# A change to a kernel

A Trainium2 kernel in Tile for eight cores. Each change is traced through the code before it is run; then its result is given, and at the end why.

## The inputs

From the reference program:

~~~python
D_MODEL = 1024
BATCH = 1
SEQ = 512
DEPTH = 1
CHUNK = 128
SGU_HEADS = 8
SGU_HEAD_DIM = D_MODEL // SGU_HEADS
SGU_WIDTH = SGU_HEADS * SGU_HEAD_DIM
POOL_WINDOWS = (2, 4, 8, 16)
POOL_GROUPS = len(POOL_WINDOWS)
POOL_WIDTH = D_MODEL
POOL_GROUP_DIM = POOL_WIDTH // POOL_GROUPS
N_BRANCHES = 2
SPLIT_SGU = 2 * SGU_WIDTH
SPLIT_POOL = SPLIT_SGU + POOL_WIDTH
IN_WIDTH = SPLIT_POOL + N_BRANCHES * D_MODEL
N_EXPERTS = 16
N_EXPERT_GROUPS = 4
EXPERTS_PER_GROUP = N_EXPERTS // N_EXPERT_GROUPS
TOP_K = 2
D_EXPERT = D_MODEL // 2
N_MOD = 6
EPS = 1e-6
kernel_name = 'hybrid_sgu_pool_grouped_moe_adaln'
_drawn_inputs = setup_float32
def setup_float32(seed: int = 0) -> dict:
    key = jax.random.key(0)
    ks = jax.random.split(key, 24)
    f32 = jnp.float32
    nrm = lambda k, shape, s: jax.random.normal(k, shape, f32) * s
    L, D = DEPTH, D_MODEL
    return {
        'x': nrm(ks[0], (BATCH, SEQ, D), 1.0),
        'c': nrm(ks[1], (BATCH, D), 1.0),
        'w_ada': nrm(ks[2], (L, D, N_MOD * D), 0.5 * D ** -0.5),
        'b_ada': nrm(ks[3], (L, N_MOD * D), 0.02),
        'norm_mix_g': 1.0 + nrm(ks[4], (L, D), 0.02),
        'w_in': nrm(ks[5], (L, D, IN_WIDTH), D ** -0.5),
        'v_norm_g': 1.0 + nrm(ks[6], (L, SGU_WIDTH), 0.02),
        'sgu_w': nrm(ks[7], (L, SGU_HEADS, CHUNK, CHUNK), CHUNK ** -0.5),
        'sgu_b': 1.0 + nrm(ks[8], (L, SGU_HEADS, CHUNK), 0.1),
        'pool_w': nrm(ks[9], (L, POOL_GROUPS, POOL_GROUP_DIM, POOL_GROUP_DIM), POOL_GROUP_DIM ** -0.5),
        'pool_scale': 1.0 + nrm(ks[10], (L, POOL_WIDTH), 0.1),
        'w_branch_a': nrm(ks[11], (L, SGU_WIDTH, D), SGU_WIDTH ** -0.5),
        'w_branch_b': nrm(ks[12], (L, POOL_WIDTH, D), POOL_WIDTH ** -0.5),
        'w_out': nrm(ks[13], (L, D, D), D ** -0.5),
        'norm_ffn_g': 1.0 + nrm(ks[14], (L, D), 0.02),
        'router_w': nrm(ks[15], (D, N_EXPERTS), D ** -0.5),
        'router_bias': nrm(ks[16], (N_EXPERTS,), 0.01),
        'w_exp_gate': nrm(ks[17], (L, N_EXPERTS, D, D_EXPERT), D ** -0.5),
        'w_exp_up': nrm(ks[18], (L, N_EXPERTS, D, D_EXPERT), D ** -0.5),
        'w_exp_down': nrm(ks[19], (L, N_EXPERTS, D_EXPERT, D), D_EXPERT ** -0.5),
        'final_norm_g': 1.0 + nrm(ks[20], (D,), 0.02),
    }
def setup_float32(seed=0):
    import zlib
    import numpy as np
    out = dict(_drawn_inputs(seed))
    spreads = {}
    factors = {'norm_mix_g': 6.159,
     'v_norm_g': 17.753,
     'final_norm_g': 8.116,
     'norm_ffn_g': 8.0,
     'router_bias': 4.248}
    for name, (base, spread) in spreads.items():
        noise = np.random.default_rng([zlib.crc32(name.encode()), seed]).standard_normal(out[name].shape)
        drawn = base * np.exp(spread * noise) if base else spread * noise
        out[name] = jnp.asarray(drawn.astype(out[name].dtype))
    for name, factor in factors.items():
        out[name] = (out[name] * factor).astype(out[name].dtype)
    return out
def setup_inputs():
    return {k: jnp.asarray(v).astype(jnp.bfloat16) for k, v in setup_float32(0).items()}
~~~

## The kernel

This version passes the check below. Parts that the changes do not touch are left out, as marked.

~~~python
import numpy as np
import ml_dtypes
from contextlib import ExitStack
import concourse.bass as bass
from concourse import mybir
AF = mybir.ActivationFunctionType
OP = mybir.AluOpType
AX = mybir.AxisListType
BF = mybir.dt.bfloat16
F32 = mybir.dt.float32
F16 = mybir.dt.float16
GROUP = [list(range(8))]
EPS = 1e-6
SYNC = mybir.DependencyInfo(mybir.DependencyClass.Sync, mybir.DependencyReason.DATA)
ALL = ("core_a", "core_b", "hbm")
QUAD = ("core_a", "core_b")
C = 160
NS = 4 * C
CX = 512 - C
NX = 4 * CX
TX = NX // 128
I32 = mybir.dt.int32
def input_shard_spec():
    return {
        "c": (None, ALL),
        "w_ada": (None, ALL, None),
# ... lines 27 to 32 left out
        "w_branch_a": (None, None, ALL),
        "w_branch_b": (None, None, ALL),
        "w_out": (None, None, ALL),
        "router_w": (ALL, None),
# ... lines 37 to 41 left out
def _const_tables():
# ... lines 43 to 46 left out
    before = (i[:, None] < i[None, :]).astype(np.float32)
    ones = np.ones((128, 128), np.float32)
    mats = np.concatenate([ident, causal_t, before, ones], axis=1).astype(bf)
    band = np.zeros((4, 128, 4, 128), np.float32)
    for g, w in enumerate((2, 4, 8, 16)):
        d = i[None, :] - i[:, None]
        inside = ((d >= 0) & (d < w)).astype(np.float32)
# ... lines 54 to 63 left out
    base = np.broadcast_to(np.tile(512 * np.arange(4) + 1, 4) / 128.0, (128, 16)).astype(np.float16)
# ... lines 65 to 72 left out
    pi_x = np.ascontiguousarray(beyond.reshape(TX, 128).T).astype(np.float32)
    return np.ascontiguousarray(np.concatenate(bits, axis=1)).view(bf), band, iota_x, pi_x
def kernel(tc, ins, outs):
    nc = tc.nc
    V, S, T, G = nc.vector, nc.scalar, nc.tensor, nc.gpsimd
# ... lines 78 to 84 left out
    sb = es.enter_context(tc.sbuf_pool(name="sb", bufs=1))
    wk = es.enter_context(tc.sbuf_pool(name="wk", bufs=2))
    pm = es.enter_context(tc.psum_pool(name="pm", bufs=8))
    def bank(shape=(128, 512), name="mm", dtype=F32):
        return pm.tile(list(shape), dtype, name=name, tag="mm")
    def after(dma, *insts):
        for i in insts:
            tc.add_manual_dep(dma.ins, i.ins.name, SYNC, reason="load order")
        return dma
    S.preload_act_table(AF.Gelu_apprx_tanh)
    cT = sb.tile([128, 1], BF, name="cT")
    nc.sync.dma_start(cT[:], ins["c"][0, :].rearrange("(p o) -> p o", o=1))
    wada = sb.tile([128, 6144], BF, name="wada", tag="wada")
    for m in range(2):
        nc.sync.dma_start(wada[:, m * 1024 : (m + 1) * 1024], ins["w_ada"][0, :, m * 1024 : (m + 1) * 1024])
    TS = NS // 128
    TW = 512 + NS + 16 + 64 + 2 * TS
    tab = sb.tile([128, TW], BF, name="tab")
    nc.sync.dma_start(tab[:, 0:128], tab_d[:, 0:128])
    ident, causal_t, before, ones = (tab[:, k * 128 : (k + 1) * 128] for k in range(4))
    iota = tab[:, 512 : 512 + NS].bitcast(F16)
    c_base = tab[:, 512 + NS : 528 + NS].bitcast(F16)
    small = tab[:, 528 + NS : TW].bitcast(F32)
    c_tie, c_low, c_pi = small[:, 0:16], small[:, 16:32], small[:, 32 : 32 + TS]
    x = sb.tile([128, 4, 1024], BF, name="x", tag="big0")
    def load_x(ch):
        return nc.sync.dma_start(x[:, ch, :], ins["x"][0, ch * 128 : (ch + 1) * 128, :])
    load_x(0)
    load_x(1)
    bmix = sb.tile([128, 2, 8], BF, name="bmix")
    nc.sync.dma_start(bmix[:], ins["b_ada"][0, 0:2048].rearrange("(m p j) -> p m j", m=2, j=8))
    gmix = sb.tile([128, 8], BF, name="gmix")
    nc.sync.dma_start(gmix[:], ins["norm_mix_g"][0, :].rearrange("(p j) -> p j", j=8))
    load_x(2)
    pid = nc.sync.partition_id()
    grp = pid // 2
    tpid = T.partition_id()
    tgrp = tpid // 2
    win_v = ins["w_in"][0, :, :].rearrange("(p j) e -> p j e", j=8)
    def win_tile(name, n):
        return sb.tile([128, 8, n], BF, name=name, tag=name)
    w_v, w_p, w_u, w_ga, w_gb = (
        win_tile(nm, n) for nm, n in (("w_v", 128), ("w_p", 128), ("w_u", 128), ("w_ga", 128), ("w_gb", 128))
    )
    hh8 = sb.tile([128, 8, 512], BF, name="hh8", tag="hh8")
    hl8 = sb.tile([128, 8, 512], F16, name="hl8", tag="hl8")
    hh = [hh8[:, j, :] for j in range(8)]
    hl = [hl8[:, j, :] for j in range(8)]
    band = sb.tile([128, 4, 128], BF, name="band")
    wpool = sb.tile([128, 2, 128], BF, name="wpool")
    rows2 = sb.tile([2, 128], BF, name="rows2")
    rows5 = sb.tile([5, 128], BF, name="rows5")
    sguw = sb.tile([128, 128], BF, name="sguw")
    sgub = sb.tile([128, 128], BF, name="sgub")
    wb, wa, wo = (sb.tile([128, 8, 128], BF, name=nm) for nm in ("wb", "wa", "wo"))
    rw = sb.tile([128, 16], BF, name="rw")
    rbias = sb.tile([128, 16], BF, name="rbias")
    fgrow = sb.tile([128, 128], BF, name="fgrow")
    paced = []
    def load(dst, src, *deps, q=nc.sync):
        paced.append(after(q.dma_start(dst, src), *deps, *paced[-3:-2]))
    def load_win(t, col, *deps):
        load(t[:], win_v[:, :, bass.ds(col, t.shape[2])], *deps)
    def load_kp(t, name, *deps):
        load(t[:], ins[name][0, :, :].rearrange("(p j) e -> p j e", j=8), *deps)
    wgu, wd = {}, {}
    def load_gate_up(e, *deps, tag=None, q=nc.sync):
        if tag:
            t = sb.tile([128, 2, 8, 256], BF, name=f"wgu{e}", tag=tag)
        else:
            t = r_p[:].rearrange("p r f -> p (r f)")[:, e * 4096 : (e + 1) * 4096]
            t = t.rearrange("p (i j f) -> p i j f", i=2, j=8)
        for i, nm in enumerate(("w_exp_gate", "w_exp_up")):
            load(t[:, i], ins[nm][0, e, :, :].rearrange("(p j) f -> p j f", j=8), *deps, q=q)
        wgu[e] = t
    def load_down(es_, tag, q=nc.sync):
        t = sb.tile([128, len(es_), 2, 1024], BF, name=f"wd{es_[0]}", tag=tag)
        for n, e in enumerate(es_):
            load(t[:, n], ins["w_exp_down"][0, e, :, :].rearrange("(a p) d -> p a d", p=128), q=q)
            wd[e] = t[:, n]
    def loads_1(dep):
        load_win(w_v, pid * 128 + 1024, dep)
        load_win(w_p, pid * 128 + 2048)
        load_win(w_u, pid * 128)
        load(tab[:, 128:], tab_d[:, 128:])
        nc.sync.dma_start(sguw[:], ins["sgu_w"][0, 0, :, :])
        nc.sync.dma_start(sgub[:], ins["sgu_b"][0, 0, :].partition_broadcast(128))
        nc.sync.dma_start(rows2[0:1, :], ins["v_norm_g"][:, :])
        nc.sync.dma_start(rows2[1:2, :], ins["pool_scale"][:, :])
        load(wada[:, 2048:4096], ins["w_ada"][0, :, 2048:4096])
        load(wada[:, 4096:6144], ins["w_ada"][0, :, 4096:6144])
        load(band[:], band_d[bass.ds(grp * 128, 128), :].rearrange("p (k q) -> p k q", k=4))
        nc.sync.dma_start(wpool[:], ins["pool_w"][0, 0, :, :].rearrange("(j p) e -> p j e", p=128))
        load_win(w_ga, pid * 128 + 3072)
        load_win(w_gb, pid * 128 + 4096)
        nc.sync.dma_start(rows5[0:1, :], ins["norm_ffn_g"][:, :])
        nc.sync.dma_start(
            rows5[1:5, :], ins["b_ada"][0, 2048:6144].rearrange("(m q) -> m q", m=4)[:, bass.ds(pid * 128, 128)]
        )
        load_kp(wa, "w_branch_a")
    def loads_2(dep):
        load_kp(wb, "w_branch_b", dep)
        load_kp(wo, "w_out")
        nc.sync.dma_start(rw[:], ins["router_w"][:, :])
        nc.sync.dma_start(rbias[:], ins["router_bias"][:].partition_broadcast(128))
        nc.sync.dma_start(fgrow[:], ins["final_norm_g"][:].partition_broadcast(128))
    r_mod = sb.tile([128, 8, 16], F32, name="r_mod")
    r_m2 = sb.tile([128, 8, 4], F32, name="r_m2")
    r_st = sb.tile([128, 8, 24], F32, name="r_st")
    r_ya = sb.tile([128, 8, 1024], BF, name="r_ya")
    r_yb = [sb.tile([128, 8, 512], BF, name=f"r_yb{i}") for i in range(2)]
    r_p = sb.tile([128, 8, 1024], BF, name="r_p")
    r_mg = [sb.tile([128, 8, 256], BF, name=f"r_mg{i}") for i in range(4)]
    r_sl = sb.tile([128, 8, 16], F32, name="r_sl")
    r_rt = sb.tile([128, 8, 68], F32, name="r_rt")
    r_x = sb.tile([128, 8, C], BF, name="r_x")
    r_y = sb.tile([128, 8, C], BF, name="r_y")
    r_o = [sb.tile([128, 8, 128], BF, name=f"r_o{i}") for i in range(4)]
    r_ss = sb.tile([128, 8, 4], F32, name="r_ss")
    class Exchange:
        def __init__(self, cc, tiles):
            self.cc, self.sem = cc, {id(t): s for t, s in zip(tiles, cc.sems)}
        def run(self, dst, src, **pattern):
            sem = self.sem[id(dst)]
            flat = dst[:].rearrange("p r f -> p (r f)") if "sizes" in pattern else dst[:]
            inc = self.cc.remote_dma_broadcast_einops(flat, src, remote_sem=sem, **pattern)
            self.cc.wait_inc(sem, inc, acquire=[dst[:]])
        def gather(self, dst, src):
            self.run(dst, src, repeat="R p f -> S p R f")
        def gather_pj(self, dst, src):
            self.run(dst, src, repeat="R (q j) f -> S (R q) (j f)", sizes={"j": 8})
        def alltoall(self, dst, src):
            self.run(dst, src, rearrange="R p (S d) -> S p R d")
        def alltoall_pj(self, dst, src):
            self.run(dst, src, rearrange="R (q j) (S f) -> S (R q) (j f)", sizes={"j": 8, "S": 8})
    arrive = [r_mod, r_m2, r_st, r_ya, *r_yb, r_p, *r_mg, r_sl, r_rt, r_x]
    E = mybir.EngineType
# ... lines 222 to 224 left out
    mhalf = sb.tile([128, 4], F32, name="mhalf")
    G.memset(mhalf[:], -0.5)
    ones32 = sb.tile([128, 128], F32, name="ones32")
    G.memset(ones32[:], 1.0)
    eps1 = sb.tile([128, 1], F32, name="eps1")
    G.memset(eps1[:], EPS)
    def rsqrt(dst, src, n):
        G.tensor_tensor(dst, src, mhalf[:, 0:n], OP.pow)
    def rsqrt_mean(dst, ssq, l):
        S.activation(l[:], ssq, AF.Ln, scale=1.0 / 1024, bias=eps1[:])
        S.activation(dst, l[:], AF.Exp, scale=-0.5)
    def lo16(ap):
        return ap.bitcast(F16)
    wz = sb.tile([128, 640], BF, name="wz")
    V.memset(wz[:], 0.0)
    cth = sb.tile([128, 1], F32, name="cth")
    S.activation(cth[:], cT[:], AF.Tanh, scale=0.5)
    cact = sb.tile([128, 1], F32, name="cact")
    V.scalar_tensor_tensor(cact[:], cth[:], 1.0, cT[:], OP.add, OP.mult)
    cact2 = sb.tile([128, 2], F16, name="cact2")
    V.tensor_scalar(cact2[:, 0:1], cact[:], 0.5, None, OP.mult)
    V.scalar_tensor_tensor(cact2[:, 1:2], cact[:], 0.5, cact2[:, 0:1], OP.mult, OP.subtract)
    def warm(n, *deps):
        ps = bank(name="warm") if n else None
        for i in range(n):
            mm = T.matmul(ps[:], wz[:, 0:128], wz[:, 128:640], start=True, stop=True)
            if i == 0:
                after(mm, *deps)
    ssx = sb.tile([128, 4], F32, name="ssx")
    junk = sb.tile([128, 1024], BF, name="junk", tag="f2")
    junk2 = sb.tile([128, 1024], BF, name="junk2", tag="ug")
    for ch in (0, 2):
        S.activation(junk[:], x[:, ch, :], AF.Square, accum_out=ssx[:, ch : ch + 1])
    warm(6)
    ps_md = bank((128, 16, 32), "ps_md")
    cact32 = cact2[:].unsqueeze(1).to_broadcast([128, 16, 2])
    for m in range(2):
        w = wada[:, m * 1024 : (m + 1) * 1024].rearrange("p (q j) -> p j q", j=8)
        for j in range(8):
            mm = T.matmul(ps_md[:, m * 8 + j, :], w[:, j, :], cact32, start=True, stop=True)
        if m == 0:
            after(load_x(3), mm)
            warm(1)
    mods = sb.tile([128, 16], F32, name="mods")
    got_mods = V.tensor_reduce(mods[:], ps_md[:, :, 0:2], axis=AX.X, op=OP.add)
    ex.gather(r_mod, mods[:])
    loads_1(got_mods)
    V.scalar_tensor_tensor(junk2[:], x[:, 1, :], 1.0, x[:, 1, :], OP.mult, OP.mult, accum_out=ssx[:, 1:2])
    xps = [bank((128, 2, 512), f"xps{i}", BF) for i in range(4)]
    for ch in range(4):
        warm((2, 0, 0, 0)[ch])
        for j in range(8):
            T.transpose(
                xps[j // 2][:, j % 2, ch * 128 : (ch + 1) * 128],
                x[:, ch, :].rearrange("t (p j) -> t j p", j=8)[:, j, :], ident,
            )
    mod1 = sb.tile([128, 16], F32, name="mod1")
    V.tensor_reduce(mod1[:], r_mod[:].rearrange("p r f -> p f r"), axis=AX.X, op=OP.add)
    V.tensor_tensor(mod1[:], mod1[:], bmix[:].rearrange("p m j -> p (m j)"), OP.add)
    amix = sb.tile([128, 8], F32, name="amix")
    V.scalar_tensor_tensor(amix[:], mod1[:, 8:16], 1.0, gmix[:], OP.add, OP.mult)
    sh2 = sb.tile([128, 8, 2], F16, name="sh2")
    V.tensor_copy(sh2[:, :, 0], mod1[:, 0:8])
    V.tensor_tensor(sh2[:, :, 1], mod1[:, 0:8], sh2[:, :, 0], OP.subtract)
    V.scalar_tensor_tensor(junk2[:], x[:, 3, :], 1.0, x[:, 3, :], OP.mult, OP.mult, accum_out=ssx[:, 3:4])
    msx = sb.tile([128, 4], F32, name="msx")
    rstdx = sb.tile([128, 4], F32, name="rstdx")
    rx = sb.tile([128, 2, 4], F32, name="rx")
    dgh = sb.tile([128, 4, 128], BF, name="dgh")
    dgl = sb.tile([128, 4, 128], F16, name="dgl")
    ps_v = bank(name="ps_v")
    vb = sb.tile([128, 128], F32, name="vb")
    ps_vb = bank((128, 128), "ps_vb")
    late = 4
    hk = sb.tile([128, 512], F32, name="hk", tag="f0")
    for n, k in enumerate((0, 2, late, 6, 1, 3, 5, 7)):
        ps = xps[k // 2][:, k % 2, :]
        if k == late:
            S.activation(hk[:], ps, AF.Copy, scale=amix[:, k : k + 1])
            continue
        S.activation(hh[k], ps, AF.Copy, scale=amix[:, k : k + 1])
        V.scalar_tensor_tensor(hl[k], ps, amix[:, k : k + 1], hh[k], OP.mult, OP.subtract)
        if n == 1:
            V.tensor_scalar(msx[:], ssx[:], 1.0 / 1024, EPS, OP.mult, OP.add)
            rsqrt(rstdx[:], msx[:], 4)
    G.tensor_copy(hh[late], hk[:])
    G.tensor_tensor(hl[late], hk[:], hh[late], OP.subtract)
    for kk in range(8):
        for i in range(2):
            T.matmul(
                ps_vb[:], sh2[:, kk, i : i + 1].to_broadcast([128, 128]), w_v[:, kk, :],
                start=(kk == 0 and i == 0), stop=(kk == 7 and i == 1),
            )
    for n, k in enumerate((0, 2, 6, 1, 3, 5, late, 7)):
        for i, h in enumerate((hh, hl)):
            for ch in range(4):
                c = slice(ch * 128, (ch + 1) * 128)
                T.matmul(
                    ps_v[:, c], h[k][:, c], w_v[:, k, :],
                    start=(n == 0 and i == 0 and ch == 0), stop=(n == 7 and i == 1), skip_group_check=True,
                )
    S.activation(vb[:], ps_vb[:], AF.Copy)
    dgv = [
        (t[:], ident.unsqueeze(1).to_broadcast([128, 4, 128]), rx[:, i, :].unsqueeze(2).to_broadcast([128, 4, 128]))
        for i, t in enumerate((dgh, dgl))
    ]
    rxh = sb.tile([128, 4], BF, name="rxh")
    G.tensor_copy(rxh[:], rstdx[:])
    G.tensor_copy(rx[:, 0, :], rxh[:])
    G.tensor_tensor(rx[:, 1, :], rstdx[:], rx[:, 0, :], OP.subtract)
    for o, a, b in dgv:
        G.tensor_tensor(o, a, b, OP.mult)
    ps_sc = bank((128, 3, 2), "ps_sc")
    def shift_col(n, w):
        for k in range(8):
            T.matmul(ps_sc[:, n, :], w[:, k, :], sh2[:, k, :], start=(k == 0), stop=(k == 7))
    shift_col(0, w_u)
    vpre = sb.tile([128, 4, 128], F32, name="vpre", tag="f0")
    vg = sb.tile([128, 4, 128], F32, name="vg", tag="vg")
    st = sb.tile([128, 24], F32, name="st")
    for ch in range(4):
        V.scalar_tensor_tensor(
            vpre[:, ch, :], ps_v[:, ch * 128 : (ch + 1) * 128], rstdx[:, ch : ch + 1], vb[:], OP.mult, OP.add
        )
        if ch % 2:
            S.activation(vg[:, ch - 1 : ch + 1, :], vpre[:, ch - 1 : ch + 1, :], AF.Gelu_apprx_tanh)
    for ch in range(4):
        got_st = V.bn_stats(st[:, ch * 6 : ch * 6 + 6], vg[:, ch, :])
    ex.gather(r_st, st[:])
    pTh = sb.tile([128, 4, 128], BF, name="pTh")
    pTl = sb.tile([128, 4, 128], F16, name="pTl")
    for ch in range(4):
        ps = bank((128, 128))
        for k in range(8):
            for i, h in enumerate((hh, hl)):
                T.matmul(
                    ps[:], h[k][:, ch * 128 : (ch + 1) * 128], w_p[:, k, :],
                    start=(k == 0 and i == 0), stop=(k == 7 and i == 1),
                )
        S.activation(pTh[:, ch, :], ps[:], AF.Copy, scale=rstdx[:, ch : ch + 1])
        V.scalar_tensor_tensor(pTl[:, ch, :], ps[:], rstdx[:, ch : ch + 1], pTh[:, ch, :], OP.mult, OP.subtract)
    def chan_major(w, ps=None, ks=range(8)):
        ps = ps or bank()
        for k in ks:
            for i, h in enumerate((hh, hl)):
                T.matmul(ps[:], w[:, k, :], h[k], start=(k == 0 and i == 0), stop=(k == 7 and i == 1))
        return ps
    ps_rr = bank()
    for i, t in enumerate((dgh, dgl)):
        T.matmul(ps_rr[:], ones, t[:].rearrange("p a b -> p (a b)"), start=(i == 0), stop=(i == 1))
    rrow = sb.tile([128, 512], F32, name="rrow", tag="rrow")
    S.activation(rrow[:], ps_rr[:], AF.Copy)
    ps_q = bank()
    for ch in range(4):
        if ch == 0:
            seq = [(pTh[:, 0, :], 0), (pTl[:, 0, :], 0), (pTh[:, 0, :], 1)]
        else:
            seq = [(t[:, ch - d, :], 2 + d) for d in range(2) for t in (pTh, pTl)]
        for i, (l, b) in enumerate(seq):
            T.matmul(
                ps_q[:, ch * 128 : (ch + 1) * 128], l, band[:, b, :], start=(i == 0), stop=(i == len(seq) - 1)
            )
    ps_u = chan_major(w_u)
    ps_t = bank((128, 648), "ps_t", BF)
    pw, prow2, prow5 = ps_t[:, 0:128], ps_t[:, 128:130], ps_t[:, 130:135]
    T.transpose(pw, sguw[:], ident)
    T.transpose(prow2, rows2[:], ident[0:2, 0:2])
    T.transpose(prow5, rows5[:], ident[0:5, 0:5])
    for ch in range(4):
        T.transpose(ps_t[:, 136 + ch * 128 : 264 + ch * 128], x[:, ch, bass.ds(tpid * 128, 128)], ident)
    ps_ga = chan_major(w_ga, ks=range(2))
    wsT = sb.tile([128, 128], BF, name="wsT")
    scol = sb.tile([128, 3], F32, name="scol")
    V.tensor_reduce(scol[:, 0:1], ps_sc[:, 0, :], axis=AX.X, op=OP.add)
    mv = sb.tile([128, 4, 2], F32, name="mv")
    for ch in range(4):
        V.bn_aggr(mv[:, ch, :], r_st[:, :, ch * 6 : ch * 6 + 6])
    vv = sb.tile([128, 4], F32, name="vv")
    V.tensor_scalar(vv[:], mv[:, :, 1], EPS, None, OP.add)
    rstdv = sb.tile([128, 4], F32, name="rstdv")
    rsqrt(rstdv[:], vv[:], 4)
    pq = sb.tile([128, 1024], BF, name="pq", tag="qh")
    S.activation(pq[:, 0:512], ps_q[:], AF.Copy)
    got_pq = V.tensor_tensor(lo16(pq[:, 512:1024]), ps_q[:], pq[:, 0:512], OP.subtract)
    ex.gather(r_p, pq[:])
    loads_2(got_pq)
    vn = sb.tile([128, 4, 128], F32, name="vn", tag="f0")
    vnh = sb.tile([128, 4, 128], BF, name="vnh")
    vnl = sb.tile([128, 4, 128], F16, name="vnl")
    for ch in range(4):
        V.tensor_scalar(vn[:, ch, :], vg[:, ch, :], mv[:, ch, 0:1], rstdv[:, ch : ch + 1], OP.subtract, OP.mult)
    S.activation(vnh[:], vn[:], AF.Copy)
    V.tensor_tensor(vnl[:], vn[:], vnh[:], OP.subtract)
    V.tensor_tensor(wsT[:], pw, causal_t, OP.mult)
    cols2 = sb.tile([128, 2], F32, name="cols2")
    V.tensor_copy(cols2[:], prow2)
    cols5 = sb.tile([128, 5], F32, name="cols5")
    V.tensor_copy(cols5[:], prow5)
    xT = sb.tile([128, 512], BF, name="xT")
    S.activation(xT[:], ps_t[:, 136:648], AF.Copy)
    vng, psc = cols2[:, 0:1], cols2[:, 1:2]
    upre = sb.tile([128, 512], F32, name="upre", tag="f1")
    V.tensor_tensor(upre[:], ps_u[:], rrow[:], OP.mult)
    ug = sb.tile([128, 512], F32, name="ug", tag="ug")
    S.activation(ug[:], upre[:], AF.Gelu_apprx_tanh, bias=scol[:, 0:1])
    ps_s = bank()
    for ch in range(4):
        o = ps_s[:, ch * 128 : (ch + 1) * 128]
        T.matmul(o, vnh[:, ch, :], wsT[:], start=True, stop=False)
        T.matmul(o, vnl[:, ch, :], wsT[:], start=False, stop=True)
    sg = sb.tile([128, 512], F32, name="sg", tag="f2")
    V.scalar_tensor_tensor(
        sg[:].rearrange("p (a b) -> p a b", a=4), ps_s[:].rearrange("p (a b) -> p a b", a=4), vng,
        sgub[:].unsqueeze(1).to_broadcast([128, 4, 128]), OP.mult, OP.add,
    )
    ya = sb.tile([128, 1024], BF, name="ya", tag="ya")
    for hf in range(2):
        c = slice(hf * 256, (hf + 1) * 256)
        V.tensor_tensor(sg[:, c], sg[:, c], ug[:, c], OP.mult)
        S.activation(ya[:, c], sg[:, c], AF.Copy)
    for hf in range(2):
        c = slice(hf * 256, (hf + 1) * 256)
        V.tensor_tensor(lo16(ya[:, hf * 256 + 512 : hf * 256 + 768]), sg[:, c], ya[:, c], OP.subtract)
    ex.gather_pj(r_ya, ya[:])
    shift_col(1, w_ga)
# ... lines 450 to 453 left out
    for s in range(8):
        for m in range(4):
            w0 = 2048 + m * 1024 + s * 128
            T.matmul(ps_m2[:, s, m, :], wada[:, w0 : w0 + 128], cact2[:], start=True, stop=True)
    mods2 = sb.tile([128, 32], F32, name="mods2")
    V.tensor_reduce(mods2[:], ps_m2[:].rearrange("p s m i -> p (s m) i"), axis=AX.X, op=OP.add)
# ... lines 460 to 462 left out
    for hf in range(2):
        ps = bank((128, 256))
        for a in range(2):
            own = r_p[:, bass.ds(tgrp * 2 + a, 1), :].rearrange("p o f -> p (o f)")
            for i in range(2):
                r = own[:, i * 512 + hf * 256 : i * 512 + (hf + 1) * 256]
                T.matmul(
                    ps[:], wpool[:, a, :], lo16(r) if i else r, start=(a == 0 and i == 0), stop=(a == 1 and i == 1)
                )
        yb = sb.tile([128, 512], BF, name=f"yb{hf}")
        S.activation(yb[:, 0:256], ps[:], AF.Copy, scale=psc)
        got_yb = V.scalar_tensor_tensor(lo16(yb[:, 256:512]), ps[:], psc, yb[:, 0:256], OP.mult, OP.subtract)
        ex.gather_pj(r_yb[hf], yb[:])
    def gate(n, ps):
        pre = sb.tile([128, 512], F32, name=f"gpre{n}", tag=f"f{n}")
        V.tensor_tensor(pre[:], ps[:], rrow[:], OP.mult)
        t = sb.tile([128, 512], F32, name=f"gate{n}")
        S.activation(t[:], pre[:], AF.Tanh, scale=0.5, bias=scol[:, n + 1 : n + 2])
        return t
    chan_major(w_ga, ps_ga, range(4, 8))
    ta = gate(0, ps_ga)
    ps_gb = chan_major(w_gb)
    mod = sb.tile([128, 4], F32, name="mod")
# ... lines 486 to 488 left out
    gmh = sb.tile([128, 1], F32, name="gmh")
    V.tensor_scalar(gmh[:], mod[:, 0:1], 0.5, None, OP.mult)
    gp = sb.tile([128, 1], F32, name="gp")
    V.scalar_tensor_tensor(gp[:], mod[:, 2:3], 1.0, gffn, OP.add, OP.mult)
    ident32 = sb.tile([128, 128], F32, name="ident32")
    G.tensor_copy(ident32[:], ident)
    rwg = sb.tile([128, 16], F32, name="rwg")
    rw32 = sb.tile([128, 16], F32, name="rw32")
    V.tensor_copy(rw32[:], rw[:])
    V.tensor_scalar(rwg[:], rw[:], gp[:], None, OP.mult)
    shb = sb.tile([128, 128], F32, name="shb")
    V.tensor_scalar(shb[:], ones, shf, None, OP.mult)
    b4 = rbias[:].rearrange("p (g e) -> p g e", g=4)
    pairb = sb.tile([128, 4, 6], F32, name="pairb")
    def pair_sums(dst, src, shape):
        V.tensor_tensor(dst[:, :, 0:2], src[:, :, 0::2], src[:, :, 1::2], OP.add)
        V.tensor_tensor(
            dst[:, :, 2:6].rearrange("p g (a b) -> p g a b", a=2),
            src[:, :, 0:2].unsqueeze(3).to_broadcast([128, shape, 2, 2]),
            src[:, :, 2:4].unsqueeze(2).to_broadcast([128, shape, 2, 2]), OP.add,
        )
    pair_sums(pairb[:], b4, 4)
    gfd = sb.tile([128, 128], BF, name="gfd")
    G.tensor_scalar(gfd[:], ident, gf, None, OP.mult)
    tb = gate(1, ps_gb)
    S.preload_act_table_set("natural_log_exp_and_others")
    m2 = sb.tile([128, 512], F32, name="m2", tag="f2")
    def branch_a(qt):
        c = slice(qt * 128, (qt + 1) * 128)
        ps_a = bank((128, 128))
        for k in range(8):
            for i in range(2):
                r = r_ya[:, k, i * 512 + qt * 128 : i * 512 + (qt + 1) * 128]
                T.matmul(ps_a[:], wa[:, k, :], lo16(r) if i else r, start=(k == 0 and i == 0), stop=(k == 7 and i == 1))
        V.scalar_tensor_tensor(m2[:, c], ta[:, c], 1.0, ps_a[:], OP.add, OP.mult)
    branch_a(0)
    for qt in range(4):
        if qt < 3:
            branch_a(qt + 1)
        c = slice(qt * 128, (qt + 1) * 128)
        ps_b = bank((128, 128))
        for k in range(8):
            for i in range(2):
                r = r_yb[qt // 2][:, k, i * 256 + (qt % 2) * 128 : i * 256 + (qt % 2) * 128 + 128]
                T.matmul(ps_b[:], wb[:, k, :], lo16(r) if i else r, start=(k == 0 and i == 0), stop=(k == 7 and i == 1))
        m1 = sb.tile([128, 128], F32, name=f"m1_{qt}")
        V.scalar_tensor_tensor(m1[:], tb[:, c], 1.0, ps_b[:], OP.add, OP.mult)
        V.tensor_tensor(m1[:], m1[:], m2[:, c], OP.add)
        mg = sb.tile([128, 256], BF, name=f"mg{qt}")
        S.activation(mg[:, 0:128], m1[:], AF.Copy)
        got_mg = V.tensor_tensor(lo16(mg[:, 128:256]), m1[:], mg[:, 0:128], OP.subtract)
        ex.gather_pj(r_mg[qt], mg[:])
    ps_sl = bank((128, 16), "ps_sl")
    T.matmul(ps_sl[:], shb[:], rw32[:], start=True, stop=True)
    slp = sb.tile([128, 16], F32, name="slp")
    V.tensor_copy(slp[:], ps_sl[:])
    ex.gather(r_sl, slp[:])
    load_gate_up(0, got_mg)
    shl = sb.tile([128, 16], F32, name="shl")
    x1 = sb.tile([128, 512], F32, name="x1", tag="vg")
    rt = sb.tile([128, 4, 17], F32, name="rt")
    sq = sb.tile([128, 128], F32, name="sq")
    ps_lg = bank((128, 4, 16), "ps_lg")
    ps_x2 = [bank((128, 128), f"ps_x2{i}") for i in range(4)]
    def out_proj(qt):
        c = slice(qt * 128, (qt + 1) * 128)
        ps_o = bank((128, 128))
        for k in range(8):
            for i in range(2):
                r = r_mg[qt][:, k, i * 128 : (i + 1) * 128]
                T.matmul(ps_o[:], wo[:, k, :], lo16(r) if i else r, start=(k == 0 and i == 0), stop=(k == 7 and i == 1))
        V.scalar_tensor_tensor(x1[:, c], ps_o[:], gmh[:], xT[:, c], OP.mult, OP.add)
    def partials(qt):
        xq = x1[:, qt * 128 : (qt + 1) * 128]
        T.matmul(ps_lg[:, qt, :], xq, rwg[:], start=(qt == 0), stop=True, skip_group_check=True)
        T.matmul(ps_x2[qt][:], xq, ident32[:], start=True, stop=True)
        S.activation(sq[:], ps_x2[qt][:], AF.Square, accum_out=rt[:, qt, 16:17])
    out_proj(0)
    for qt in range(1, 4):
        out_proj(qt)
        partials(qt - 1)
    partials(3)
    got_rt = V.tensor_copy(rt[:, :, 0:16], ps_lg[:])
# ... lines 572 to 575 left out
    R = sb.tile([128, 4, 17], F32, name="R")
# ... lines 577 to 579 left out
    def t4(name, n=4, dt=F32):
        return sb.tile([128, 4, n], dt, name=name)
    rstd2 = sb.tile([128, 4], F32, name="rstd2")
    rsqrt_mean(rstd2[:], R[:, :, 16], sb.tile([128, 4], F32, name="ln2"))
    lg = t4("lg", 16)
    V.tensor_tensor(lg[:], R[:, :, 0:16], rstd2[:].unsqueeze(2).to_broadcast([128, 4, 16]), OP.mult)
    V.tensor_tensor(lg[:], lg[:], shl[:].unsqueeze(1).to_broadcast([128, 4, 16]), OP.add)
    mx = sb.tile([128, 4], F32, name="mx")
    V.tensor_reduce(mx[:], lg[:], axis=AX.X, op=OP.max)
    V.tensor_tensor(lg[:], lg[:], mx[:].unsqueeze(2).to_broadcast([128, 4, 16]), OP.subtract)
    ez = t4("ez", 16)
    S.activation(ez[:], lg[:], AF.Exp)
    x1n = sb.tile([128, 4, 128], BF, name="x1n")
    for ch in range(4):
        S.activation(x1n[:, ch, :], ps_x2[ch][:], AF.Copy, scale=rstd2[:, ch : ch + 1])
    S.preload_act_table(AF.Silu)
    sm = sb.tile([128, 4], F32, name="sm_")
    got_sm = V.tensor_reduce(sm[:], ez[:], axis=AX.X, op=OP.add)
    pair = sb.tile([128, 16, 6], F32, name="pair")
    pair_sums(pair[:], ez[:].rearrange("p c (g e) -> p (c g) e", g=4), 16)
    pairs = sb.tile([128, 4, 24], F32, name="pairs")
    V.tensor_tensor(
        pairs[:], pairb[:].rearrange("p g s -> p (g s)").unsqueeze(1).to_broadcast([128, 4, 24]),
        sm[:].unsqueeze(2).to_broadcast([128, 4, 24]), OP.mult,
    )
    V.tensor_tensor(pair[:], pair[:], pairs[:].rearrange("p c (g s) -> p (c g) s", g=4), OP.add)
    score = t4("score")
    V.tensor_reduce(score[:].rearrange("p c g -> p (c g)"), pair[:], axis=AX.X, op=OP.max)
    E4 = sb.tile([128, 4, 4, 4], F32, name="E4")
    V.tensor_tensor(
        E4[:], score[:].unsqueeze(3).to_broadcast([128, 4, 4, 4]),
        score[:].unsqueeze(2).to_broadcast([128, 4, 4, 4]), OP.subtract,
    )
    V.tensor_tensor(
        E4[:], E4[:], c_tie.rearrange("p (a b) -> p a b", a=4).unsqueeze(1).to_broadcast([128, 4, 4, 4]), OP.is_gt
    )
    Mb = sb.tile([128, 16], BF, name="Mb")
# ... lines 617 to 620 left out
    ps_k = bank((128, 20), "ps_k")
    part = dict(skip_group_check=True)
    T.matmul(ps_k[:, 0:16], ones, c_base, start=True, stop=False, **part)
    T.matmul(ps_k[:, 0:16], before, Mb[:], start=False, stop=False, **part)
    for d in range(1, 4):
        T.matmul(ps_k[:, 4 * d : 16], ones, Mb[:, 0 : 16 - 4 * d], start=False, stop=(d == 3), **part)
    for ch in range(4):
        T.matmul(ps_k[:, 16:20], ones, Mb[:, ch * 4 : ch * 4 + 4], start=False, stop=(ch == 3), **part)
    Q = sb.tile([128, 16], F32, name="Q")
    V.tensor_tensor(Q[:], ps_k[:, 0:16], Mf, OP.mult)
    top = sb.tile([128, 1], F32, name="top")
    V.tensor_reduce(top[:], ps_k[:, 16:20], axis=AX.X, op=OP.max)
    slot = sb.tile([128, 4], F32, name="slot")
    V.tensor_reduce(slot[:], Q[:].rearrange("p (c g) -> p c g", c=4), axis=AX.X, op=OP.add)
    P = sb.tile([128, 4, NS], BF, name="P", tag="big0")
    for ch in range(4):
        V.tensor_scalar(P[:, ch, :], iota, slot[:, ch : ch + 1], None, OP.is_equal)
    flag = sb.tile([128, 1], I32, name="flag")
    V.tensor_scalar(flag[:], top[:], float(C), None, OP.is_gt)
    xs = sb.tile([128, 4, 2, C], BF, name="xs")
    ps_xs = [bank((128, C), f"ps_xs{g}") for g in range(4)]
    for ch in range(4):
        for g in range(4):
            T.matmul(ps_xs[g][:], x1n[:, ch, :], P[:, ch, g * C : (g + 1) * C], start=(ch == 0), stop=(ch == 3))
    for g in range(4):
        two = ps_xs[g][:].unsqueeze(1).to_broadcast([128, 2, C])
        if g % 2:
            got_xs = S.activation(xs[:, g, :, :], two, AF.Identity, scale=gp[:], bias=shf)
        else:
            V.tensor_scalar(xs[:, g, :, :], two, gp[:], shf, OP.mult, OP.add)
    ex.alltoall_pj(r_x, xs[:].rearrange("p g h c -> p (g h c)"))
# ... lines 652 to 654 left out
    tmp = sb.tile([128, 16, 4], F32, name="tmp")
    selg, pg, rk, cw = t4("selg"), t4("pg"), t4("rk"), t4("cw")
    ca = sb.tile([128, 4, 4, 4], F32, name="ca")
    cb = sb.tile([128, 4, 4, 4], F32, name="cb")
    cs = sb.tile([128, 4], F32, name="cs")
    cwb = t4("cwb", 4, BF)
    dg2 = sb.tile([128, 4, 128], F16, name="dg2")
    sel = t4("sel", 16)
    def token_weights():
        V.tensor_tensor(
            sel[:], rbias[:].unsqueeze(1).to_broadcast([128, 4, 16]), sm[:].unsqueeze(2).to_broadcast([128, 4, 16]),
            OP.mult,
        )
        V.tensor_tensor(sel[:], sel[:], ez[:], OP.add)
        Mx = Mf.unsqueeze(2).to_broadcast([128, 16, 4])
        for src, dst in ((sel, selg), (ez, pg)):
            V.tensor_tensor(tmp[:], src[:].rearrange("p c (g e) -> p (c g) e", g=4), Mx, OP.mult)
            V.tensor_reduce(dst[:], tmp[:].rearrange("p (c g) e -> p c e g", c=4), axis=AX.X, op=OP.add)
        other = selg[:].unsqueeze(2).to_broadcast([128, 4, 4, 4])
        mine = selg[:].unsqueeze(3).to_broadcast([128, 4, 4, 4])
        V.tensor_tensor(ca[:], other, mine, OP.is_equal)
        lowb = c_low.rearrange("p (a b) -> p a b", a=4).unsqueeze(1).to_broadcast([128, 4, 4, 4])
        V.tensor_tensor(ca[:], ca[:], lowb, OP.mult)
        V.tensor_tensor(cb[:], other, mine, OP.is_gt)
# ... lines 679 to 682 left out
        V.reciprocal(cs[:], cs[:])
        V.tensor_tensor(cwb[:], cw[:], cs[:].unsqueeze(2).to_broadcast([128, 4, 4]), OP.mult)
        for ch in range(4):
            V.tensor_scalar(dg2[:, ch, :], ident, slot[:, ch : ch + 1], None, OP.mult)
    cwr = sb.tile([128, 4, C], BF, name="cwr")
    cw4 = sb.tile([4, C], BF, name="cw4")
    Pg = P[:].rearrange("p a (g c) -> p a g c", g=4)
    def weight_rows():
        ps = bank((4, C))
        for ch in range(4):
            T.matmul(
                ps[:], cwb[:, ch, :], Pg[:, ch, bass.ds(tgrp, 1), :].rearrange("p o c -> p (o c)"),
                start=(ch == 0), stop=(ch == 3),
            )
        S.activation(cw4[:], ps[:], AF.Copy)
    def spread_rows():
        for e2 in range(2):
            ps = bank((128, 2, C))
            for e in range(2):
                one = ident[0:4, 2 * e2 + e : 2 * e2 + e + 1].to_broadcast([4, 128])
                T.matmul(ps[:, e, :], one, cw4[:], start=True, stop=True)
            S.activation(cwr[:, 2 * e2 : 2 * e2 + 2, :], ps[:], AF.Copy)
    srow = sb.tile([128, 640], F16, name="srow")
    PT = r_ya[:].rearrange("p r f -> p (r f)")[:, 0 : TS * 512].rearrange("p (t n) -> p t n", t=TS)
    def slot_rows():
        ps = bank()
        T.matmul(ps[:], ones, dg2[:].rearrange("p a b -> p (a b)"), start=True, stop=True)
        S.activation(srow[:, 0:512], ps[:], AF.Copy)
    main.__exit__(None, None, None)
    over = nc.values_load(flag[0:1, 0:1], min_val=0, max_val=1)
    def beyond():
# ... lines 714 to 717 left out
        big = flat[0][:, 3 * NX : 3 * NX + 8 * CX].rearrange("p (s c) -> p s c", s=8)
        acts = [t[:].rearrange("p k n -> p (k n)")[:, i * CX : (i + 1) * CX] for t in (wa, wb, wo, w_u) for i in range(2)]
        rx2, ry2 = (flat[i][:, 0 : 8 * CX].rearrange("p (r c) -> p r c", r=8) for i in (1, 2))
        iox, ysx = flat[3][:, 0:NX], flat[3][:, 0:NX]
# ... lines 722 to 724 left out
        pix = sb.tile([128, TX], F32, name="pix")
        cwx4 = sb.tile([4, CX], BF, name="cwx4")
        nc.sync.dma_start(iox, iota_d[:, :])
        nc.sync.dma_start(pix[:], pi_d[:, :])
        with tc.collective(replica_groups=GROUP, shared_outs=[rx2, ry2], sems=2) as cc:
            more = Exchange(cc, [rx2, ry2])
            token_weights()
            for ch in range(4):
                V.tensor_scalar(Px[ch], lo16(iox), slot[:, ch : ch + 1], None, OP.is_equal)
            for g in range(4):
                ps = bank((128, CX))
# ... lines 736 to 739 left out
                V.tensor_scalar(
                    big[:, 2 * g : 2 * g + 2, :], ps[:].unsqueeze(1).to_broadcast([128, 2, CX]), gp[:], shf,
                    OP.mult, OP.add,
                )
            more.alltoall_pj(rx2, big.rearrange("p s c -> p (s c)"))
            ps = bank((4, CX))
            for ch in range(4):
                own = Px[ch].rearrange("p (g c) -> p g c", g=4)[:, bass.ds(tgrp, 1), :].rearrange("p o c -> p (o c)")
                T.matmul(ps[:], cwb[:, ch, :], own, start=(ch == 0), stop=(ch == 3))
            V.tensor_copy(cwx4[:], ps[:])
            for e in range(4):
                ps = bank((128, CX))
                T.matmul(ps[:], ident[0:4, e : e + 1].to_broadcast([4, 128]), cwx4[:], start=True, stop=True)
                V.tensor_copy(cwx[:, e, :], ps[:])
            slot_rows()
# ... lines 755 to 786 left out
        for ch in range(4):
# ... lines 788 to 792 left out
    yt = sb.tile([128, 8, C], BF, name="yt")
    ys = sb.tile([128, 4, C], BF, name="ys")
    ysT = sb.tile([128, 5, 128], BF, name="ysT")
    sso = sb.tile([128, 4], F32, name="sso")
    snd = [sb.tile([128, 128], BF, name=f"snd{ch}") for ch in range(4)]
    ssr = sb.tile([128, 4], F32, name="ssr")
    rso = sb.tile([128, 4], F32, name="rso")
    act_t = [sb.tile([128, C], BF, name=f"act{i}") for i in range(8)]
    ots = [sb.tile([128, 8, 128], BF, name=f"ot{ch}", tag=("gate0", "gate1", "qh", "ya")[ch]) for ch in range(4)]
    ln3 = sb.tile([128, 4], F32, name="ln3")
    def rest(tail):
        aT = []
        def expert_in(e, a):
            ps = bank((128, 2, C))
            for i in range(2):
                for k in range(8):
                    T.matmul(
                        ps[:, i, :], wgu[e][:, i, k, a * 128 : (a + 1) * 128], r_x[:, k, :], start=(k == 0), stop=(k == 7)
                    )
            return ps
        def expert_mul(ps):
            sgl = wk.tile([128, C], BF, name="sgl")
            S.activation(sgl[:], ps[:, 0, :], AF.Silu)
            su = wk.tile([128, C], BF, name="su", bufs=4)
            V.tensor_tensor(su[:], sgl[:], ps[:, 1, :], OP.mult)
            return su
        def expert_act(e, a, su):
            act = act_t[2 * e + a]
            V.tensor_tensor(act[:], su[:], cwr[:, e, :], OP.mult)
            aT.append(act)
# ... lines 823 to 862 left out
        for ch in range(4):
# ... lines 864 to 868 left out
        for ch in range(4):
            jk = wk.tile([128, 128], BF, name="jk")
# ... lines 871 to 873 left out
        for ch in range(4):
# ... lines 875 to 877 left out
        for ch in range(4):
# ... lines 879 to 881 left out
    def to_the_end():
        arrive = [r_y, r_ss, *r_o]
        with tc.collective(replica_groups=GROUP, shared_outs=[t[:] for t in arrive], sems=len(arrive)) as cc:
            rest(Exchange(cc, arrive))
# ... lines 886 to 892 left out
~~~

## The check

Each version is built for the chip and then run in the instruction-level simulator with its race detector on. The run must end, and the outputs must be finite and agree with the reference within bounds. A version can fail by a data race, a semaphore race, a deadlock, NaN or inf, wrong values, a read of memory that it has not written, or a refusal by the build. The simulator fills memory that was never written with NaN and refuses most reads of bytes that still belong to an earlier tile. Tile gives a tile its slot at its first write; tiles of one tag take their slots in the order in which the code first writes them, while other ready work may be reordered; a deadlock over slots is found when the kernel is built.

## Change 1, to the kernel above

~~~diff
--- before.py
+++ after.py
@@ -163,7 +163,9 @@
             load(t[:, n], ins["w_exp_down"][0, e, :, :].rearrange("(a p) d -> p a d", p=128), q=q)
             wd[e] = t[:, n]
     def loads_1(dep):
-        load_win(w_v, pid * 128 + 1024, dep)
+        for half in range(2):
+            j = slice(4 * half, 4 * half + 4)
+            load(w_v[:, j, :], win_v[:, j, bass.ds(pid * 128 + 1024, 128)], *([] if half else [dep]))
         load_win(w_p, pid * 128 + 2048)
         load_win(w_u, pid * 128)
         load(tab[:, 128:], tab_d[:, 128:])
@@ -182,8 +184,7 @@
             rows5[1:5, :], ins["b_ada"][0, 2048:6144].rearrange("(m q) -> m q", m=4)[:, bass.ds(pid * 128, 128)]
         )
         load_kp(wa, "w_branch_a")
-    def loads_2(dep):
-        load_kp(wb, "w_branch_b", dep)
+        load_kp(wb, "w_branch_b")
         load_kp(wo, "w_out")
         nc.sync.dma_start(rw[:], ins["router_w"][:, :])
         nc.sync.dma_start(rbias[:], ins["router_bias"][:].partition_broadcast(128))
@@ -275,7 +276,7 @@
         warm((2, 0, 0, 0)[ch])
         for j in range(8):
             T.transpose(
-                xps[j // 2][:, j % 2, ch * 128 : (ch + 1) * 128],
+                xps[j % 4][:, j // 4, ch * 128 : (ch + 1) * 128],
                 x[:, ch, :].rearrange("t (p j) -> t j p", j=8)[:, j, :], ident,
             )
     mod1 = sb.tile([128, 16], F32, name="mod1")
@@ -294,35 +295,42 @@
     dgl = sb.tile([128, 4, 128], F16, name="dgl")
     ps_v = bank(name="ps_v")
     vb = sb.tile([128, 128], F32, name="vb")
+    ps_vr = bank((2, 128), "ps_vr")
     ps_vb = bank((128, 128), "ps_vb")
-    late = 4
-    hk = sb.tile([128, 512], F32, name="hk", tag="f0")
-    for n, k in enumerate((0, 2, late, 6, 1, 3, 5, 7)):
-        ps = xps[k // 2][:, k % 2, :]
-        if k == late:
-            S.activation(hk[:], ps, AF.Copy, scale=amix[:, k : k + 1])
-            continue
-        S.activation(hh[k], ps, AF.Copy, scale=amix[:, k : k + 1])
-        V.scalar_tensor_tensor(hl[k], ps, amix[:, k : k + 1], hh[k], OP.mult, OP.subtract)
-        if n == 1:
-            V.tensor_scalar(msx[:], ssx[:], 1.0 / 1024, EPS, OP.mult, OP.add)
-            rsqrt(rstdx[:], msx[:], 4)
-    G.tensor_copy(hh[late], hk[:])
-    G.tensor_tensor(hl[late], hk[:], hh[late], OP.subtract)
-    for kk in range(8):
-        for i in range(2):
+    V.tensor_scalar(msx[:], ssx[:], 1.0 / 1024, EPS, OP.mult, OP.add)
+    rsqrt(rstdx[:], msx[:], 4)
+    hk = {k: sb.tile([128, 512], F32, name=f"hk{k}", tag=t) for k, t in ((5, "f0"), (7, "f1"))}
+    for k in (0, 1, 5, 2, 3, 7, 4, 6):
+        ps = xps[k % 4][:, k // 4, :]
+        if k in hk:
+            S.activation(hk[k][:], ps, AF.Copy, scale=amix[:, k : k + 1])
+            G.tensor_copy(hh[k], hk[k][:])
+            G.tensor_tensor(hl[k], hk[k][:], hh[k], OP.subtract)
+        else:
+            S.activation(hh[k], ps, AF.Copy, scale=amix[:, k : k + 1])
+            V.scalar_tensor_tensor(hl[k], ps, amix[:, k : k + 1], hh[k], OP.mult, OP.subtract)
+    def v_rows(ks):
+        for k in ks:
+            T.matmul(ps_vr[:], sh2[:, k, :], w_v[:, k, :], start=(k == 0), stop=(k == 7))
+    vrh = sb.tile([2, 128], BF, name="vrh")
+    vrl = sb.tile([2, 128], F16, name="vrl")
+    S.activation(vrh[:], ps_vr[:], AF.Copy)
+    V.tensor_tensor(vrl[:], ps_vr[:], vrh[:], OP.subtract)
+    seq = "h0 h1 l0 h2 h5 l1 h3 l2 l5 l3 h4 h7 l4 h6 l6 l7".split()
+    v_rows(range(4))
+    for n, p in enumerate(seq):
+        if n == 2:
+            v_rows(range(4, 8))
+        if n == 15:
+            for i, t in enumerate((vrh, vrl)):
+                T.matmul(ps_vb[:], ones[0:2, :], t[:], start=(i == 0), stop=(i == 1))
+        k = int(p[1])
+        for ch in range(4):
+            c = slice(ch * 128, (ch + 1) * 128)
             T.matmul(
-                ps_vb[:], sh2[:, kk, i : i + 1].to_broadcast([128, 128]), w_v[:, kk, :],
-                start=(kk == 0 and i == 0), stop=(kk == 7 and i == 1),
+                ps_v[:, c], (hh if p[0] == "h" else hl)[k][:, c], w_v[:, k, :],
+                start=(n == 0 and ch == 0), stop=(n == 15), skip_group_check=True,
             )
-    for n, k in enumerate((0, 2, 6, 1, 3, 5, late, 7)):
-        for i, h in enumerate((hh, hl)):
-            for ch in range(4):
-                c = slice(ch * 128, (ch + 1) * 128)
-                T.matmul(
-                    ps_v[:, c], h[k][:, c], w_v[:, k, :],
-                    start=(n == 0 and i == 0 and ch == 0), stop=(n == 7 and i == 1), skip_group_check=True,
-                )
     S.activation(vb[:], ps_vb[:], AF.Copy)
     dgv = [
         (t[:], ident.unsqueeze(1).to_broadcast([128, 4, 128]), rx[:, i, :].unsqueeze(2).to_broadcast([128, 4, 128]))
@@ -405,9 +413,8 @@
     rsqrt(rstdv[:], vv[:], 4)
     pq = sb.tile([128, 1024], BF, name="pq", tag="qh")
     S.activation(pq[:, 0:512], ps_q[:], AF.Copy)
-    got_pq = V.tensor_tensor(lo16(pq[:, 512:1024]), ps_q[:], pq[:, 0:512], OP.subtract)
+    V.tensor_tensor(lo16(pq[:, 512:1024]), ps_q[:], pq[:, 0:512], OP.subtract)
     ex.gather(r_p, pq[:])
-    loads_2(got_pq)
     vn = sb.tile([128, 4, 128], F32, name="vn", tag="f0")
     vnh = sb.tile([128, 4, 128], BF, name="vnh")
     vnl = sb.tile([128, 4, 128], F16, name="vnl")
@@ -521,10 +528,7 @@
                 r = r_ya[:, k, i * 512 + qt * 128 : i * 512 + (qt + 1) * 128]
                 T.matmul(ps_a[:], wa[:, k, :], lo16(r) if i else r, start=(k == 0 and i == 0), stop=(k == 7 and i == 1))
         V.scalar_tensor_tensor(m2[:, c], ta[:, c], 1.0, ps_a[:], OP.add, OP.mult)
-    branch_a(0)
-    for qt in range(4):
-        if qt < 3:
-            branch_a(qt + 1)
+    def branch_b(qt):
         c = slice(qt * 128, (qt + 1) * 128)
         ps_b = bank((128, 128))
         for k in range(8):
@@ -538,6 +542,13 @@
         S.activation(mg[:, 0:128], m1[:], AF.Copy)
         got_mg = V.tensor_tensor(lo16(mg[:, 128:256]), m1[:], mg[:, 0:128], OP.subtract)
         ex.gather_pj(r_mg[qt], mg[:])
+        return got_mg
+    for qt in range(3):
+        branch_a(qt)
+    branch_b(0)
+    branch_a(3)
+    for qt in range(1, 4):
+        got_mg = branch_b(qt)
     ps_sl = bank((128, 16), "ps_sl")
     T.matmul(ps_sl[:], shb[:], rw32[:], start=True, stop=True)
     slp = sb.tile([128, 16], F32, name="slp")
~~~

### Trace

1. Hunks in order.
 - `loads_1`: `w_v` arrives in two `load` calls over j 0:4 and 4:8; only the first carries `dep`.
 - `loads_2` is folded into `loads_1`; the `got_pq` wait on `wb` goes, and so does the call.
 - Transposes write `xps[j % 4][:, j // 4, ...]` instead of `xps[j // 2][:, j % 2, ...]`.
 - New PSUM tile `ps_vr` (2 x 128, tag mm); `hk` becomes two tiles on tags f0 and f1; new `vrh`, `vrl`; the `ps_vb` product is now `ones[0:2, :]` against those rows; the `ps_v` order follows the string `seq`.
 - `branch_a` and `branch_b` are called in a new order; `got_mg` comes back from a function.

2. Split load of `w_v`. Half 0 writes `w_v[:, 0:4, :]`, half 1 writes `w_v[:, 4:8, :]`; the source slices use the same j with the column `pid * 128 + 1024`. Together they cover all 8 x 128 columns. Does half 1 need `got_mods`? That edge is labelled "load order" in `after`, so it is pacing; `w_v` is on its own tag and has no earlier tenant. `paced[-3:-2]` gives an empty slice while fewer than three entries exist, then the third from the end. The indices move by one and each edge still points backwards. This closes.

3. Folded loads. `wb`, `wo`, `rw`, `rbias`, `fgrow` are fresh tiles, each named before `loads_1` is defined. The overflow path's reuse of `wb` and `wo` lies far later. `got_pq` has no other use in the printed lines. Losing the wait alters timing only.

4. Transposes. The writer at j = 5 uses `xps[1][:, 1, ...]`; the reader at k = 5 uses `xps[5 % 4][:, 5 // 4, :]`, the same place. For j = 0: bank 0 half 0; j = 7: bank 3 half 1. Each tile is 2 x 512 x 2 bytes = 2048, one bank. Pairs of columns are unit-step and of even length, so the narrow transpose writes fall in aligned words, as the Trainium skill's PSUM page requires. Consistent.

5. `hk` tags. `hk5` on f0 is followed there by `vpre`, then `vn`; `hk7` on f1 is followed by `upre` and `gpre1`. All are 2048 bytes per partition. The last reads of both are `G.tensor_tensor(hl[k], hk[k][:], hh[k], OP.subtract)`, which do not depend on later tenants. GpSimd reads SBUF only, since ScalarE has moved the data out of PSUM first. No cycle shows.

6. Mean and rsqrt. `msx` now reads `ssx` before the k loop. Columns 0 and 2 come from the `AF.Square` loop, 1 and 3 from the two `junk2` instructions, all earlier in the text. Closed by those four writers.

7. `ps_vr`, by program order. Who writes it? Only `T.matmul(ps_vr[:], sh2[:, k, :], w_v[:, k, :], ...)` inside `v_rows`. The `def v_rows(ks):` line issues nothing. The lines that follow are, in order:
 - `S.activation(vrh[:], ps_vr[:], AF.Copy)`
 - `V.tensor_tensor(vrl[:], ps_vr[:], vrh[:], OP.subtract)`
 - `seq = ...`
 - `v_rows(range(4))`, the first call
 - the loop, where n == 2 calls `v_rows(range(4, 8))`.
 Both reads are therefore traced before any of the eight matmuls. Could dependency tracking put them after k = 7? Dependencies follow the access history of the tile as traced: at the activation `ps_vr` has no writer, so there is no read-after-write edge. The matmul at k = 0 instead becomes a write-after-read behind both reads. The scheduler may not turn that round.

8. What do those reads see? A tile takes its slot at its first write, and `ps_vr` has had none, so the ScalarE read is of a tile without written contents. Whatever bank stands behind it, the bytes are either never written or belong to an earlier tile of tag mm such as `warm` or `ps_md`. No earlier statement puts anything under the name `ps_vr`: the `bank((2, 128), "ps_vr")` call only names it. The fault is met on every schedule.

9. Consequence further down. At n == 15 `ps_vb` would take `ones[0:2, :]` (K = 2) times `vrh` and `vrl`, then `vb` and `vpre`. The operands are legal: both start at partition 0 and give a 128 x 128 output. `vrh` and `vrl` do have writers before this, but those hold nothing of the shift rows; the true eight-step sum in `ps_vr` is never read. Even if the read were allowed, the shift term of v would be lost or NaN.

10. `seq`. h terms: 0, 1, 2, 5, 3, 4, 7, 6; l terms: 0, 1, 2, 5, 3, 4, 6, 7. Sixteen entries, each k once per kind. `start` is set at n = 0, ch = 0 alone: it clears the bank's bits, and columns of ch 1 to 3 overwrite at their first matmul. `v_rows` works in another bank, with `start` at k = 0 only. That part holds.

11. Banks. Around here xps takes four, with `ps_v`, `ps_vr` and `ps_vb` three more, so seven of eight. `warm` and `ps_md` finish on their own, so the count shows no slot cycle by itself.

12. Branches. The order becomes a0, a1, a2, b0, a3, b1, b2, b3. `branch_b(qt)` reads `m2[:, c]`, written by `branch_a(qt)` earlier in every case: b0 after a0, b3 after a3. `got_mg` is bound by the loop's last trip before `load_gate_up(0, got_mg)`. Each `ps_a` is drained by its own VectorE instruction, so no bank is held on. Sound.

13. Weighing. Splits, index changes, tags and branch order all hold; one ordering does not. `vrh` and `vrl` are computed from `ps_vr` ahead of its only writers, so the first event should be a read of an unwritten tile, certain on every schedule. NaN in `vb` or a builder refusal of the same read are lesser possibilities for how it is reported. The forecast is a failure by unwritten memory.

Verdict before the run: it reads memory that it has not written, or goes out of bounds (chance of passing: 3 in 100).

### Result

The version read memory that it had not written, or went out of bounds.

~~~text
concourse.bass_interp.WorkerFailure: Worker process crashed during simulation: 1 (exit code 1), 2 (exit code 1), 3 (exit code 1), 4 (exit code 1), 5 (exit code 1), 6 (exit code 1), 7 (exit code 1), 8 (exit code 1)
Worker 1 raised RuntimeError: Attempt to read data for psum tensor ps_vr_297 (id: 10) accessed memory that's potentially conflicting with
- warm_187 (line 89, id: 1)
(The other workers' errors are in this exception's `raised`, and on stderr.)
~~~

## Trying a fix

Steps 7 and 8 found this fault: the read of `ps_vr_297` (id 10), refused against `warm_187` (line 89, id 1), is traced before the matmuls in `v_rows`. The two reads have to follow `v_rows(range(4, 8))` and precede n == 15.

~~~diff
--- before.py
+++ after.py
@@ -315,6 +315,4 @@
     vrh = sb.tile([2, 128], BF, name="vrh")
     vrl = sb.tile([2, 128], F16, name="vrl")
-    S.activation(vrh[:], ps_vr[:], AF.Copy)
-    V.tensor_tensor(vrl[:], ps_vr[:], vrh[:], OP.subtract)
     seq = "h0 h1 l0 h2 h5 l1 h3 l2 l5 l3 h4 h7 l4 h6 l6 l7".split()
     v_rows(range(4))
@@ -322,4 +320,6 @@
         if n == 2:
             v_rows(range(4, 8))
+            S.activation(vrh[:], ps_vr[:], AF.Copy)
+            V.tensor_tensor(vrl[:], ps_vr[:], vrh[:], OP.subtract)
         if n == 15:
             for i, t in enumerate((vrh, vrl)):
~~~

All eight accumulating matmuls now precede both reads, and both row tiles are written before the `ps_vb` product at n == 15. The sum of the two rows restores the shift term. `ps_vr` takes a bank before `ps_v`; with four `xps` tiles and `ps_vb` that makes seven of eight, and nothing waits in a circle. A second fault in the split loads, the order of the branches or the left-out lines remains possible but unlikely. Chance of passing: 88 in 100.

The patched version passed the check.

The pass confirms that the reads belong after the second `v_rows` call; the patched version was not run on a chip. This cures the fault: both row tiles now take the finished sum. It adds no order beyond what the data needs and gives up no part of the change. The split load, the new transpose layout and the branch order passed only together with the rest, so none is proven alone.

## Why change 1 failed

Dependencies are recorded in program order, so a read gets a read-after-write edge only from a write traced before it; and the simulator refuses most reads of bytes that still belong to an earlier tile. The first half comes from how the tile's accesses are traced, the second from the check's description. Before the change, the `ps_vb` matmuls all stood above `S.activation(vb[:], ps_vb[:], AF.Copy)`, which protected the shift term.

A chip would be harmed too (not run): it would copy stale bank contents into `vrh` and `vrl`, then through `ps_vb` into `vb`, so v would be wrong.

The trace in hindsight. Step 7 decided it, by listing reads and calls in program order; step 8 named `warm` among the possible earlier owners. Its open choice between unwritten and foreign bytes is settled as foreign.

Step 5 lists `vpre` and `vn` as the later tenants of f0 and leaves out `gpre0`, which changes nothing in its argument. Recounted: eight `ps_vr` matmuls, sixteen entries in `seq`, seven banks. Steps 10, 11 and 12 agree with the pass of the patched version.

To carry over. When a change wraps the writes of a tile in a helper function, place each read of the tile against the helper's calls, not its definition: a read recorded before the last call gets no edge from that call.
